# A change to a kernel

A Trainium2 kernel in Tile for eight cores. Each change is traced through the code before it is run; then its result is given, and at the end why.

## The inputs

From the reference program:

~~~python
D_MODEL = 1024
BATCH = 1
SEQ = 512
DEPTH = 4
N_MIXERS = 3
ATTN_HEADS = 16
ATTN_KV_HEADS = 2
ATTN_GROUP = ATTN_HEADS // ATTN_KV_HEADS
HEAD_DIM = 64
WINDOW = 128
QKV_DIM = (ATTN_HEADS + 2 * ATTN_KV_HEADS) * HEAD_DIM
CONV_WIDTH = 31
HGRN_EXPAND = 128
HGRN_HEADS = D_MODEL // HGRN_EXPAND
HGRN_KDIM = HGRN_EXPAND
HGRN_VDIM = D_MODEL // HGRN_HEADS
FORGET_DIM = HGRN_HEADS * HGRN_KDIM
HGRN_CHUNK = 64
D_FF = 4 * D_MODEL
NORM_EPS = 1e-6
N_ATTN_LAYERS = (DEPTH + 2) // 3
N_CONV_LAYERS = (DEPTH + 1) // 3
N_HGRN_LAYERS = DEPTH // 3
kernel_name = "hybrid_swa_conformer_hgrn2_trunk"
_drawn_inputs = setup_float32
def setup_float32(seed: int = 0) -> dict:
    key = jax.random.key(0)
    ks = jax.random.split(key, 24)
    nrm = lambda k, shape, s: jax.random.normal(k, shape, jnp.float32) * s
    D = D_MODEL
    return {
        "x": nrm(ks[0], (BATCH, SEQ, D), 1.0),
        "attn_w_qkv": nrm(ks[1], (N_ATTN_LAYERS, D, QKV_DIM), D ** -0.5),
        "attn_sinks": nrm(ks[2], (N_ATTN_LAYERS, ATTN_HEADS), 0.5),
        "attn_w_o": nrm(ks[3], (N_ATTN_LAYERS, ATTN_HEADS * HEAD_DIM, D), (ATTN_HEADS * HEAD_DIM) ** -0.5),
        "conv_w_pw1": nrm(ks[4], (N_CONV_LAYERS, D, 2 * D), D ** -0.5),
        "conv_b_pw1": nrm(ks[5], (N_CONV_LAYERS, 2 * D), 0.02),
        "conv_w_dw": nrm(ks[6], (N_CONV_LAYERS, CONV_WIDTH, D), CONV_WIDTH ** -0.5),
        "conv_b_dw": nrm(ks[7], (N_CONV_LAYERS, D), 0.02),
        "conv_ln_g": 1.0 + nrm(ks[8], (N_CONV_LAYERS, D), 0.02),
        "conv_ln_b": nrm(ks[9], (N_CONV_LAYERS, D), 0.02),
        "conv_w_pw2": nrm(ks[10], (N_CONV_LAYERS, D, D), D ** -0.5),
        "conv_b_pw2": nrm(ks[11], (N_CONV_LAYERS, D), 0.02),
        "hgrn_w_qfig": nrm(ks[12], (N_HGRN_LAYERS, D, 2 * FORGET_DIM + 2 * D), D ** -0.5),
        "hgrn_lower_bounds": nrm(ks[13], (DEPTH, FORGET_DIM), 0.1),
        "hgrn_norm_g": 1.0 + nrm(ks[14], (N_HGRN_LAYERS, D), 0.02),
        "hgrn_w_o": nrm(ks[15], (N_HGRN_LAYERS, D, D), D ** -0.5),
        "norm_mixer": 1.0 + nrm(ks[16], (DEPTH, D), 0.02),
        "norm_mlp": 1.0 + nrm(ks[17], (DEPTH, D), 0.02),
        "mlp_w1": nrm(ks[18], (DEPTH, D, D_FF), D ** -0.5),
        "mlp_w2": nrm(ks[19], (DEPTH, D_FF, D), D_FF ** -0.5),
        "final_norm": 1.0 + nrm(ks[20], (D,), 0.02),
    }
def setup_float32(seed=0):
    import zlib
    import numpy as np
    out = dict(_drawn_inputs(seed))
    spreads = {}
    factors = {'conv_b_pw1': 19.442,
     'conv_b_dw': 15.77,
     'conv_ln_g': 47.592,
     'conv_ln_b': 46.51,
     'conv_b_pw2': 27.377,
     'hgrn_lower_bounds': 8.0,
     'hgrn_norm_g': 31.217,
     'norm_mixer': 3.382,
     'final_norm': 25.106,
     'attn_sinks': 4.074,
     'norm_mlp': 3.638}
    for name, (base, spread) in spreads.items():
        noise = np.random.default_rng([zlib.crc32(name.encode()), seed]).standard_normal(out[name].shape)
        drawn = base * np.exp(spread * noise) if base else spread * noise
        out[name] = __import__('jax').numpy.asarray(drawn.astype(out[name].dtype))
    for name, factor in factors.items():
        out[name] = (out[name] * factor).astype(out[name].dtype)
    return out
def setup_inputs():
    return {k: jnp.asarray(v).astype(jnp.bfloat16) for k, v in setup_float32(0).items()}
~~~

## The kernel

This version passes the check below. Parts that the changes do not touch are left out, as marked.

~~~python
import math
import numpy as np
from concourse import mybir
import concourse.bass as bass
import concourse.tile as tile
AX = ("core_a", "core_b", "hbm")
BF = mybir.dt.bfloat16
F32 = mybir.dt.float32
ACT = mybir.ActivationFunctionType
ALU = mybir.AluOpType
NL = 4
EPS = 1e-6
GROUP = [list(range(8))]
AG = "R p f -> S p R f"
A2A = "R p S f -> S p R f"
NS = 4
T = 128
FFLOOR = math.exp(-9.7)
def input_shard_spec():
    return {
        "mlp_w1": (None, None, AX),
        "mlp_w2": (None, AX, None),
# ... lines 23 to 36 left out
def alibi_table():
    q = np.arange(128)[:, None]
    s = np.arange(256)[None, :]
    dist = 128 + q - s
    ok = (dist >= 0) & (dist < 128)
    t = np.zeros((8, 128, 512), np.float32)
    for h in range(16):
        slope = np.float32(2.0 ** (-8.0 * (h + 1) / 16))
        t[h // 2, :, (h % 2) * 256:(h % 2 + 1) * 256] = np.where(ok, -slope * dist.astype(np.float32), -1e30)
    return t
def bf_consts():
    import ml_dtypes
    c = np.zeros((128, 516), np.float32)
    c[:, 0:128] = np.eye(128)
    s = np.arange(128)[:, None]
    t = np.arange(128)[None, :]
    c[:, 128:256] = (s // 32 == t // 32) & (s <= t)
    c[:, 256:384] = 1.0 / 1024
    c[:, 384:512] = 1.0
    c[:, 512:516] = np.arange(128)[:, None] // 32 == np.arange(4)[None, :]
    return c.astype(ml_dtypes.bfloat16)
BIAS = 4.0
WARM = 11
def span(ap):
    es = mybir.dt.size(ap.dtype)
    ps, pn = ap.ap[0]
    off = ap.offset
    p0, f0 = off // ps, off % ps
    ext = sum((n - 1) * abs(st) for st, n in list(ap.ap)[1:])
    return ap.name, p0, p0 + pn, f0 * es, (f0 + ext + 1) * es
def cols(ap):
    n = 1
    for d in list(ap.shape)[1:]:
        n *= d
    return n
def in_psum(ap):
    return ap.space == bass.MemoryType.PSUM
class Op:
    __slots__ = ("i", "opts", "deps", "users", "s", "prio", "start", "done", "eng", "kind", "dur", "ndep", "ready", "inst", "rel", "after", "first")
class Plan:
    def __init__(self):
        self.ops, self.acc, self.s = [], {}, 0
    def add(self, opts, w, r, kind="op", dur=0.0, rel=0.0):
        o = Op()
        o.i, o.opts, o.s, o.kind, o.dur, o.rel = len(self.ops), opts, self.s, kind, dur, rel
        o.users, o.inst, o.after, o.first = [], None, [], False
        deps = {}
        pe = "pe" in opts
        for aps, wr in ((r, False), (w, True)):
            for ap in aps:
                n, p0, p1, f0, f1 = span(ap)
                bank = in_psum(ap)
                for (q0, q1, g0, g1, i, iw) in self.acc.get(n, ()):
                    hit = p0 < q1 and q0 < p1 and f0 < g1 and g0 < f1 or bank and pe != ("pe" in self.ops[i].opts)
                    if (wr or iw) and hit and i != o.i:
                        if kind == "load" and self.ops[i].kind == "load":
                            deps.update((d, True) for d in self.ops[i].deps)
                        else:
                            deps[i] = True
        for aps, wr in ((r, False), (w, True)):
            for ap in aps:
                n, p0, p1, f0, f1 = span(ap)
                lst = self.acc.setdefault(n, [])
                if wr:
                    lst[:] = [x for x in lst if not (p0 <= x[0] and x[1] <= p1 and f0 <= x[2] and x[3] <= f1)]
                lst.append((p0, p1, f0, f1, o.i, wr))
        o.deps = sorted(deps)
        for d in o.deps:
            self.ops[d].users.append(o.i)
        self.ops.append(o)
        return o
    @staticmethod
    def lat(a, b):
        if a.kind in ("send", "load"):
            return 0.0
        if a.eng == "pe":
            return 0.0 if b == "pe" else 0.2
        return 0.14
    def schedule(self):
        ops = self.ops
        for o in reversed(ops):
            c = min(c for c, _ in o.opts.values())
            tail = max((ops[u].prio for u in o.users), default=0.0)
            o.prio = c + tail + {"send": 0.7 + o.dur, "load": 2.0 + o.dur}.get(o.kind, 0.15)
            if o.first:
                o.prio = 1e4 - o.i
        for o in ops:
            o.ndep, o.ready = len(o.deps), o.rel
        free = {e: 0.0 for e in ("pe", "act", "dve", "pool", "sp")}
        pend = {e: [] for e in free}
        dma = 0.0
        for o in ops:
            if not o.ndep:
                for e in o.opts:
                    pend[e].append(o)
        order = []
        rank = lambda o: o.prio + BIAS * (NS - 1 - o.s)
        while len(order) < len(ops):
            best = None
            for e, lst in pend.items():
                if lst:
                    lst[:] = [o for o in lst if o.start is None] if e in ("act", "dve") else lst
                if not lst:
                    continue
                t = max(free[e], min(o.ready + o.opts[e][0] * 0.0 for o in lst))
                if best is None or t < best[0]:
                    best = (t, e)
            t, e = best
            o = max((o for o in pend[e] if o.ready <= t + 1e-9), key=rank)
            pend[e].remove(o)
            c = o.opts[e][0]
            o.start, o.eng = t, e
            free[e] = t + c
            o.done = t + c
            if o.kind == "send":
                dma = max(dma, t + c + 0.37) + o.dur
                o.done = dma + 0.3
            elif o.kind == "load":
                dma = max(dma, t + 1.4) + o.dur
                o.done = dma + 0.6
            order.append(o)
            for u in o.users:
                v = ops[u]
                v.ndep -= 1
                if not v.ndep:
                    v.ready = v.rel
                    for e2 in v.opts:
                        pend[e2].append(v)
                    for d in v.deps:
                        a = ops[d]
                        v.ready = max(v.ready, a.done + (0.14 if len(v.opts) > 1 and a.eng != "pe" and a.kind == "op" else self.lat(a, e2)))
        self.length = max(o.done for o in ops)
        return sorted(order, key=lambda o: (o.start, o.i))
class K:
    def __init__(self, tc, ins, outs):
        self.tc, self.nc, self.ins, self.out = tc, tc.nc, ins, outs[0]
    def run(self):
        tc = self.tc
        with (
            tc.sbuf_pool(name="per", bufs=1) as per,
            tc.psum_pool(name="ps", bufs=1) as ps,
            tc.manual_schedule(),
        ):
            self.per, self.psp = per, ps
            self.tiles, self.plan = {}, Plan()
            self.body()
    def p(self, shape, dt, name):
        if name not in self.tiles:
            self.tiles[name] = self.per.tile(shape, dt, name=name)
        return self.tiles[name]
    w = p
    def mm(self, lst, r, w):
        nc = self.nc
        cost = 0.0
        for out, l, rh, st, sp in lst:
            cost += cols(rh) * (4 if rh.dtype == F32 else 1) / 1950
        def fn():
            for out, l, rh, st, sp in lst:
                i = nc.tensor.matmul(out, lhsT=l, rhs=rh, start=st, stop=sp)
            return i
        return self.plan.add({"pe": (cost, fn)}, w, r)
    def tr(self, out, in_, ident):
        return self.plan.add({"pe": (0.07, lambda: self.nc.tensor.transpose(out, in_, ident))}, [out], [in_, ident])
    def act(self, out, in_, func, bias=None, scale=None, accum=None):
        kw = {k: v for k, v in (("bias", bias), ("scale", scale), ("accum_out", accum)) if v is not None}
        isap = lambda v: v is not None and not isinstance(v, float)
        cost = cols(out) / 1200 + 0.09 + 0.093 * sum(map(isap, (scale,))) + (0.05 if isap(bias) else 0) + (0.093 if accum is not None else 0)
        r = [in_] + [v for v in (bias, scale) if isap(v)]
        return self.plan.add({"act": (cost, lambda: self.nc.scalar.activation(out, in_, func, **kw))}, [out] + ([accum] if accum is not None else []), r)
    def dve_cost(self, out, ins, kind):
        n = cols(out)
        if any(in_psum(a) for a in ins + [out]):
            rate = 1
        else:
            b16 = all(a.dtype == BF for a in ins + [out])
            rate = {"ts": 4 if b16 else 2, "tt": 2 if b16 else 1, "stt": 1}[kind]
        return n / 960 / rate + 0.07
    def tt(self, out, a, b, op):
        return self.plan.add({"dve": (self.dve_cost(out, [a, b], "tt"), lambda: self.nc.vector.tensor_tensor(out, a, b, op=op))}, [out], [a, b])
    def stt(self, out, a, sc, b, op0, op1):
        r = [a, b] + ([] if isinstance(sc, float) else [sc])
        return self.plan.add({"dve": (self.dve_cost(out, [a, b], "stt") + 0.06, lambda: self.nc.vector.scalar_tensor_tensor(out, a, sc, b, op0=op0, op1=op1))}, [out], r)
    def ts(self, out, a, s1, s2, op0, op1=None):
        aps = [v for v in (s1, s2) if v is not None and not isinstance(v, float)]
        kw = {} if op1 is None else {"op1": op1}
        return self.plan.add({"dve": (self.dve_cost(out, [a], "ts") + 0.06 * len(aps), lambda: self.nc.vector.tensor_scalar(out, a, s1, s2, op0=op0, **kw))}, [out], [a] + aps)
    def dve(self, cost, fn, w, r):
        return self.plan.add({"dve": (cost, fn)}, w, r)
    def copy(self, out, in_, scale=None):
        nc = self.nc
        ap = scale is not None
        c_act = cols(out) / 1200 + 0.09 + (0.093 if ap else 0)
        c_dve = self.dve_cost(out, [in_], "ts") + (0.06 if ap else 0)
        f_act = (lambda: nc.scalar.activation(out, in_, ACT.Copy, scale=scale)) if ap else (lambda: nc.scalar.activation(out, in_, ACT.Copy))
        f_dve = (lambda: nc.vector.tensor_scalar(out, in_, scale, None, op0=ALU.mult)) if ap else (lambda: nc.vector.tensor_copy(out, in_))
        return self.plan.add({"act": (c_act, f_act), "dve": (c_dve, f_dve)}, [out], [in_] + ([scale] if ap else []))
    def memset(self, ap, v):
        return self.plan.add({"dve": (cols(ap) / 960 + 0.02, lambda: self.nc.vector.memset(ap, v))}, [ap], [])
    def load(self, out, in_, dur, eng="sp", rel=0.0):
        q = {"sp": self.nc.sync, "act": self.nc.scalar}[eng]
        return self.plan.add({eng: (max(0.57, dur) if eng == "sp" else 0.6, lambda: q.dma_start(out=out, in_=in_))}, [out], [], "load", dur, rel)
    def send(self, dst, src, pat, rearr=False, hold=None, join=None):
        k = self.used if join is None else self.held
        self.used += join is None
        kw = {"rearrange": pat} if rearr else {"repeat": pat}
        nb = 1
        for d in dst.shape:
            nb *= d
        dur = nb * mybir.dt.size(dst.dtype) / 360e3 + 0.01
        def fn():
            sem = self.slots[k]
            inc = self.cc.remote_dma_broadcast_einops(dst, src, remote_sem=sem, **kw)
            if hold is not None:
                hold.extend([k, inc, dst])
            elif join is not None:
                self.cc.wait_inc(sem, inc + join[1], acquire=[dst, join[2]])
            else:
                self.cc.wait_inc(sem, inc, acquire=[dst])
        if hold is not None:
            self.joined, self.held = dst, k
        return self.plan.add({"pool": (0.1, fn)}, [dst] if join is None else [dst, self.joined], [src], "send", dur)
    def proj(self, out, w, c0, c1, act):
        self.mm([(out, w[:, b, c0:c1], act[:, b, :], b == 0, b == 7) for b in range(8)], [w[:, :, c0:c1], act[:]], [out])
    def proj_tok(self, out, w, c0, c1, act):
        self.mm([(out, act[:, b, :], w[:, b, c0:c1], b == 0, b == 7) for b in range(8)], [w[:, :, c0:c1], act[:]], [out])
    def one(self, out, l, rh):
        self.mm([(out, l, rh, True, True)], [l, rh], [out])
    def setup(self):
        nc, ins = self.nc, self.ins
# ... lines 266 to 268 left out
        self.load(self.xt[0][:], xv[0], 0.73, "act")
        eye = nc.inline_tensor(consts[:, 0:128].copy())
        self.eye = self.p([128, 128], BF, "eye")
        self.load(self.eye[:], eye[:, :], 0.2, "act")
        self.ident = self.eye[:]
        pr0 = self.p([8, 128], BF, "pr0")
        self.load(pr0[:], ins["norm_mixer"][0, :].rearrange("(b f) -> b f", f=128), 0.05, "act")
# ... lines 276 to 284 left out
        pr1 = self.p([9, 128], BF, "pr1")
        self.plan.add({"act": (1.3, lambda: nc.scalar.add_instruction(mybir.InstLoadActFuncSet(name=nc.get_next_instruction_name(), act_func_set_id=6, engine=mybir.EngineType.Activation, ins=[], outs=[])))}, [], [])
        self.wq = {j: (self.p([128, 8, 128], BF, "wq"), self.p([128, 8, 128], BF, "wkv")) for j in range(2)}
        self.wo = {l: self.p([128, 8, 128], BF, f"wo{l % 2}") for l in range(NL)}
        self.w1 = {l: self.p([128, 8, 512], BF, f"w1{l % 2}") for l in range(NL)}
        self.w2 = {l: self.p([128, 4, 1024], BF, f"w2{l % 2}") for l in range(NL)}
        self.diag = self.p([128, 32, 128], BF, "dq")
        self.wqfig = self.diag[:].rearrange("p (b c) f -> p b (c f)", b=8)
        self.wpw1 = self.p([128, 8, 256], BF, "wpw1")
        self.load_mixer(0)
# ... lines 295 to 301 left out
        self.load(self.alibi[:], ab[bass.ds(pid, 1), :, :].rearrange("o p (h s) -> p (o h) s", h=2), 0.73)
        self.load(self.xt[3][:], xv[3], 0.73)
        self.load(self.x_own[:], ins["x"][0].rearrange("(n p) f -> p n f", p=128)[:, :, bass.ds(pid * 128, 128)], 0.7)
        self.load(pr1[0:4, :], ins["norm_mixer"][:, bass.ds(pid * 128, 128)], 0.05)
        self.load(pr1[4:8, :], ins["norm_mlp"][:, :], 0.05)
        self.load(pr1[8:9, :], ins["final_norm"][:].unsqueeze(0), 0.05)
        self.load_tail(0)
        self.load(self.cb[:], cb[:, :], 0.4)
        for o in self.plan.ops:
            if o.kind == "load":
                o.first = True
        self.epsc = self.p([128, 1], F32, "epsc")
        self.memset(self.epsc[:], EPS)
        self.kvT = [self.p([128, 512], (F32, BF)[j], f"kvT{j}") for j in range(2)]
        self.memset(self.kvT[0][64:128, :], 0.0)
        self.vx = [self.p([128, T], BF, f"vx{k}") for k in range(NS)]
        self.vt = self.p([128, NS, 192], BF, "vt")
        self.qT = [[self.p([128, 2, T], (F32, BF)[j], f"qT{k}{j}") for k in range(NS)] for j in range(2)]
        for k in range(NS):
            self.memset(self.qT[0][k][64:128, :, :], 0.0)
            self.memset(self.vx[k][0:64, :], 0.0)
        self.memset(self.vt[:], 0.0)
        self.onesf = self.p([128, 128], F32, "onesf")
        self.memset(self.onesf[:], 1.0)
        self.sinkf = self.p([128, 4], F32, "sinkf")
        xo = [self.p([128, 8, T], BF, f"xo{s}") for s in range(NS)]
        self.xb = [dict(o=xo[s], a=xo[s], m=self.p([128, 8, T], BF, f"xm{s}"), n=self.p([128, 8, T], BF, f"xn{s}")) for s in range(NS)]
        self.xr = [dict(m=self.p([128, T], BF, f"rm{s}"), n=self.p([128, T], BF, f"rn{s}")) for s in range(NS)]
        self.xc = [self.p([128, 2 * T], F32, f"xc{s}") for s in range(NS)]
        self.zeroed = []
        for s in range(NS):
            self.zeroed.append([self.memset(z[:], 0.0) for z in (self.xr[s]["m"], self.xr[s]["n"], self.xc[s])])
        self.copy(self.sinkf[:], self.sinkb[:])
        self.hres = [self.p([128, T], F32, f"hres{s}") for s in range(NS)]
        self.bk = [[self.psp.tile([128, 512], F32, name=f"bk{s}{k}") for k in range(2)] for s in range(NS)]
        pt = self.bk[0][1][:].bitcast(BF)
        self.g0 = self.p([128, 8], F32, "g0")
        self.tr(pt[:, 0:8], pr0[:], self.ident[0:8, 0:8])
        self.copy(self.g0[:], pt[:, 0:8])
        self.g = self.p([128, 9], F32, "g")
        self.pr1 = pr1
        u = self.p([128, 30 + 512], BF, "u")
        self.memset(u[:], 0.0)
        for k in range(WARM):
            self.one(self.bk[3][1][:], u[:, 0:128], u[:, 0:512])
            self.plan.ops[-1].first = True
    def setup_late(self):
        nc, V, ins, pid = self.nc, self.nc.vector, self.ins, self.pid
        pr2 = self.p([42, 128], BF, "pr2")
        for k, n in enumerate(["conv_b_dw", "conv_ln_g", "conv_ln_b", "conv_b_pw2", "hgrn_norm_g"]):
            self.load(pr2[k:k + 1, :], ins[n][0:1, :], 0.02, rel=14.0)
        self.load(pr2[5:9, :], ins["hgrn_lower_bounds"][:, :], 0.02, rel=14.0)
        for k in range(2):
            self.load(pr2[9 + k:10 + k, :], ins["conv_b_pw1"][0:1, bass.ds(pid * 128 + 1024 * k, 128)], 0.02, rel=14.0)
        self.load(pr2[11:42, :], ins["conv_w_dw"][0], 0.02, rel=14.0)
        for k in range(NS):
            self.memset(self.qT[1][k][64:128, :, :], 0.0)
        self.u = self.tiles["u"]
        self.kti = [self.p([128, 4, 4, 32], BF, f"kti{k}") for k in range(NS)]
        self.lf = [self.p([128, 4, 33], F32, f"lf{k}") for k in range(NS)]
        for k in range(NS):
            self.memset(self.kti[k][:], 0.0)
            self.memset(self.lf[k][:, :, 0:1], 0.0)
        self.bpad = [self.p([128, 4, 33], F32, f"bpad{k}") for k in range(NS)]
# ... lines 366 to 372 left out
        pt = self.bk[0][1][:].bitcast(BF)
        self.tr(pt[:, 0:42], pr2[:], self.ident[0:42, 0:42])
        self.c2 = self.p([128, 42], F32, "c2")
        c2 = self.c2
        self.copy(c2[:], pt[:, 0:42])
        self.d2 = self.p([128, 8], F32, "d2")
        d2 = self.d2
        self.ts(d2[:, 3:4], c2[:, 4:5], 128 ** -0.5, None, ALU.mult)
        lm = self.p([128, 8], F32, "lm")
        self.dve(0.08, lambda: V.tensor_reduce(lm[:, 0:1], c2[:, 5:9], axis=mybir.AxisListType.X, op=ALU.max), [lm[:, 0:1]], [c2[:, 5:9]])
        self.ts(lm[:, 1:2], lm[:, 0:1], -1.0, None, ALU.mult)
        self.act(lm[:, 2:6], c2[:, 5:9], ACT.Exp, bias=lm[:, 1:2], accum=lm[:, 6:7])
        self.dve(0.08, lambda: V.reciprocal(lm[:, 6:7], lm[:, 6:7]), [lm[:, 6:7]], [lm[:, 6:7]])
        self.tt(lm[:, 7:8], lm[:, 3:4], lm[:, 4:5], ALU.add)
        self.tt(lm[:, 7:8], lm[:, 7:8], lm[:, 6:7], ALU.mult)
        self.copy(d2[:, 4:5], lm[:, 7:8])
        self.ts(d2[:, 5:6], lm[:, 7:8], -1.0, 1.0, ALU.mult, ALU.add)
        self.ts(d2[:, 6:7], lm[:, 7:8], -1.0, FFLOOR, ALU.mult, ALU.add)
        for k in range(31):
            self.copy(self.diag[:, k, :], self.ident, scale=c2[:, 11 + k:12 + k])
    def load_mixer(self, l):
        ins, pid = self.ins, self.pid
        view = lambda ap: ap.rearrange("(b p) f -> p b f", p=128)
        rel = (0.0, 18.0, 55.0, 85.0)[l]
        if l % 3 == 0:
            src, wq = ins["attn_w_qkv"][l // 3], self.wq[l // 3]
            for w, lo, n, off, d in ((wq[0], 0, 128, pid * 128, 1.46), (wq[1], 0, 64, self.pid64 + 1024, 0.73), (wq[1], 64, 64, self.pid64 + 1152, 0.73)):
                self.load(w[:, :, lo:lo + n], view(src[:, bass.ds(off, n)]), d, rel=rel)
        else:
            src, w, n = (ins["conv_w_pw1"][0], self.wpw1[:], 2) if l == 1 else (ins["hgrn_w_qfig"][0], self.wqfig, 4)
            for k in range(n):
                self.load(w[:, :, 128 * k:128 * k + 128], view(src[:, bass.ds(pid * 128 + 1024 * k, 128)]), 1.46, rel=rel)
    def load_tail(self, l):
        ins = self.ins
        view = lambda ap: ap.rearrange("(b p) f -> p b f", p=128)
        rel = (0.0, 22.0, 60.0, 90.0)[l]
        src = (ins["attn_w_o"][0], ins["conv_w_pw2"][0], ins["hgrn_w_o"][0], ins["attn_w_o"][1])[l]
        for k in range(2):
            self.load(self.wo[l][:, 4 * k:4 * k + 4, :], view(src)[:, 4 * k:4 * k + 4, :], 0.73, rel=rel)
        v1, v2 = view(ins["mlp_w1"][l]), view(ins["mlp_w2"][l])
        for k in range(4):
            self.load(self.w1[l][:, 2 * k:2 * k + 2, :], v1[:, 2 * k:2 * k + 2, :], 0.73, rel=rel)
        for k in range(4):
            self.load(self.w2[l][:, k:k + 1, :], v2[:, k:k + 1, :], 0.73, rel=rel)
    def make_row(self, s, reg, dst, hold=None):
        sq = self.w([128, T], BF, f"sq{s}")
        self.act(sq[:], self.hres[s][:], ACT.Square)
        self.one(reg, self.ones, sq[:])
        row = self.w([1, T], BF, f"row{s}")
        self.copy(row[:], reg[0:1, :])
        self.send(dst[0:8, :], row[:], "R p f -> S (R p) f", hold=hold)
    def rstd_bc(self, s, rows, power, reg):
        self.one(reg, self.o1024, rows[:])
        r = self.w([128, T], F32, f"rstd{s}")
        self.act(r[:], reg, ACT.Ln, bias=self.epsc[:])
        self.act(r[:], r[:], ACT.Exp, scale=power)
        return r
    def rstd_col(self, s, rows, reg):
        if rows is not None:
            self.one(reg, rows[:], self.o1024[:, 0:1])
        r = self.w([128, 1], F32, f"rstdc{s}")
        self.act(r[:], reg, ACT.Ln, bias=self.epsc[:])
        self.act(r[:], r[:], ACT.Exp, scale=-0.5)
        return r
    def sigmoid(self, out, x):
        self.act(out, x, ACT.Exp, scale=-1.0)
        self.act(out, out, ACT.Ln, bias=1.0)
        self.act(out, out, ACT.Exp, scale=-1.0)
    def attn(self, j, s, act, rows):
        nc = self.nc
        V = nc.vector
# ... lines 444 to 497 left out
        u, c2 = self.u, self.c2
# ... lines 499 to 505 left out
        th = self.w([128, T], F32, f"th{s}")
# ... lines 507 to 522 left out
        m2 = self.w([128, T], F32, f"m2{s}")
# ... lines 524 to 533 left out
        th = self.w([128, T], F32, f"th{s}")
# ... lines 535 to 538 left out
    def hgrn(self, s, act, rows):
        V = self.nc.vector
# ... lines 541 to 549 left out
        qfs = self.w([128, 3 * T], F32, f"qfs{s}")
        th = self.w([128, 4, T], F32, f"part{s}")
# ... lines 552 to 555 left out
        self.copy(vt[:], b0[:, 384:512], scale=rc[:])
        self.sigmoid(th[:, 1, :], th[:, 1, :])
        x = self.w([128, T], F32, f"gs{s}")
        self.ts(x[:], th[:, 1, :], d2[:, 5:6], d2[:, 6:7], ALU.mult, ALU.max)
        lf = self.lf[s]
        self.act(lf[:, :, 1:33], x[:].rearrange("p (c t) -> p c t", t=32), ACT.Ln, bias=d2[:, 4:5])
        bp = self.bpad[s]
        fl = lambda a: a.rearrange("p c t -> p (c t)")
        self.dve(0.34, lambda: V.tensor_tensor_scan(fl(bp[:]), fl(self.smask[:]), fl(lf[:]), 0.0, op0=ALU.mult, op1=ALU.add), [bp[:]], [self.smask[:], lf[:]])
        k = self.w([128, T], F32, f"as{s}")
        self.ts(k[:], x[:], -1.0, d2[:, 5:6], ALU.mult, ALU.add)
        k3 = k[:].rearrange("p (c t) -> p c t", t=32)
        ch = lambda a: a[:].rearrange("p (c t) -> p c t", t=32)
        el = self.w([128, T], F32, f"th{s}")
        self.tt(ch(el), bp[:, :, 32:33].broadcast_to([128, 4, 32]), bp[:, :, 1:33], ALU.subtract)
        self.act(el[:], el[:], ACT.Exp)
        kl = self.w([128, T], BF, f"hkl{s}")
        self.tt(kl[:], k[:], el[:], ALU.mult)
        e0 = self.w([128, T], F32, f"z{s}")
        self.act(ch(e0), bp[:, :, 1:33], ACT.Exp)
        vm = self.w([128, 4, 128], BF, f"vm{s}")
        vb, cbc = vt[:].unsqueeze(1).broadcast_to([128, 4, 128]), self.chot.unsqueeze(2).broadcast_to([128, 4, 128])
        self.dve(0.6, lambda: V.tensor_tensor(vm[:], vb, cbc, op=ALU.mult), [vm[:]], [vt[:], self.chot])
        pt = b1[:].bitcast(BF)[:, 512:640]
        self.tr(pt, kl[:], self.ident)
        klT = self.w([128, 128], BF, f"hklT{s}")
        self.copy(klT[:], pt)
        self.one(b0[:], klT[:], vm[:].rearrange("p c v -> p (c v)"))
        for c in range(4):
            g = 4 * s + c
            src = b0[:, 128 * c:128 * c + 128]
            if g == 15:
                break
            if g == 0:
                self.copy(self.S[0][:], src)
            else:
                self.stt(self.S[g % 2][:], self.S[(g - 1) % 2][:], e0[:, 32 * c + 31:32 * c + 32], src, ALU.mult, ALU.add)
            self.copy(self.Sb[:, g + 1, :], self.S[g % 2][:])
        kti = self.kti[s]
        ek = self.w([128, 4, 4, 32], F32, f"hek{s % 2}")
        for i in range(4):
            m = 8 * (i + 1)
            self.tt(ek[:, i, :, 0:m], bp[:, :, 8 * i:8 * i + 1].broadcast_to([128, 4, m]), bp[:, :, 1:1 + m], ALU.subtract)
            self.act(ek[:, i, :, 0:m], ek[:, i, :, 0:m], ACT.Exp)
            self.tt(kti[:, i, :, 0:m], k3[:, :, 0:m], ek[:, i, :, 0:m], ALU.mult)
        e1 = self.w([128, T], F32, f"he1{s}")
        e14 = e1[:].rearrange("p (c i t) -> p c i t", c=4, i=4)
        self.tt(e14, bp[:, :, 1:33].rearrange("p c (i t) -> p c i t", i=4),
                bp[:, :, 0:32].rearrange("p c (i t) -> p c i t", i=4)[:, :, :, 0:1].broadcast_to([128, 4, 4, 8]), ALU.subtract)
        self.act(e1[:], e1[:], ACT.Exp)
        self.sigmoid(th[:, 0, :], th[:, 0, :])
        q = self.w([128, T], F32, f"m2{s}")
        self.tt(q[:], th[:, 0, :], qfs[:, 0:T], ALU.mult)
        qt = self.w([128, T], BF, f"hqt{s}")
        self.tt(qt[:], q[:], e1[:], ALU.mult)
        qb = self.w([128, T], BF, f"hqb{s}")
        self.tt(qb[:], q[:], e0[:], ALU.mult)
        at = b1[:, 0:128]
        atn = at.rearrange("p (c i t) -> p c i t", c=4, i=4)
        self.mm([(atn[:, :, i, :], kti[:, i, :, :].rearrange("p c t -> p (c t)"), ch(qt)[:, :, 8 * i:8 * i + 8], True, True) for i in range(4)],
                [kti[:], qt[:]], [at])
        ats = self.w([128, 128], BF, f"hat{s}")
        self.stt(ats[:], at, 1e30, self.cmask, ALU.min, ALU.mult)
        op = b1[:, 384:512]
        cs = [c for c in range(4) if 4 * s + c > 0]
        self.mm([(op, vt[:], ats[:], True, False)] + [(op[:, 32 * c:32 * c + 32], self.Sb[:, 4 * s + c, :], qb[:, 32 * c:32 * c + 32], False, c == 3) for c in cs],
                [vt[:], ats[:], self.Sb[:, 4 * s + cs[0]:4 * s + 4, :], qb[:]], [op])
        sq = self.w([128, T], BF, f"sq{s}")
        self.act(sq[:], op, ACT.Square, scale=1.0 / 128)
        pr = b0[:, 128:256]
        self.one(pr, self.ones, sq[:])
        rs = self.w([128, T], F32, f"rstd{s}")
        self.act(rs[:], pr, ACT.Ln, bias=self.epsc[:])
        self.act(rs[:], rs[:], ACT.Exp, scale=-0.5)
        self.sigmoid(th[:, 2, :], th[:, 2, :])
        sg = self.w([128, T], F32, f"hsg{s}")
        self.tt(sg[:], th[:, 2, :], qfs[:, 2 * T:3 * T], ALU.mult)
        self.tt(sg[:], sg[:], rs[:], ALU.mult)
        oT = self.w([128, T], BF, f"oT{s}")
        self.stt(oT[:], op, d2[:, 3:4], sg[:], ALU.mult, ALU.mult)
        self.send(self.xb[s]["o"][:], oT[:], AG)
    def start(self, s):
        b0, b1 = self.bk[s]
        xt, xn = self.xt[s], self.xb[s]["n"]
        pt = b0[:].bitcast(BF)
        for k in range(8):
            self.tr(pt[:, 128 * k:128 * k + 128], xt[:, 128 * k:128 * k + 128], self.ident)
        for k in range(2):
            p3 = pt[:, 512 * k:512 * k + 512].rearrange("p (b t) -> p b t", t=T)
            self.tt(xn[:, 4 * k:4 * k + 4, :], p3, self.g0[:, 4 * k:4 * k + 4].unsqueeze(2).broadcast_to([128, 4, T]), ALU.mult)
        junk = self.w([128, 4, T], F32, f"part{s}")[:].rearrange("p a t -> p (a t)").bitcast(BF)
        ss = self.w([128, 2], F32, f"ss{s}")
        self.act(junk, xt[:], ACT.Square, accum=ss[:, 0:1])
        self.act(ss[:, 1:2], ss[:, 0:1], ACT.Ln, bias=self.epsc[:], scale=1.0 / 1024)
        self.act(ss[:, 1:2], ss[:, 1:2], ACT.Exp, scale=-0.5)
        dgf = self.w([128, T], F32, f"z{s}")
        self.copy(dgf[:], self.ident, scale=ss[:, 1:2])
    def first_rstd(self, s):
        reg = self.bk[s][1][:, 0:T]
        self.one(reg, self.onesf[:], self.tiles[f"z{s}"][:])
        r = self.w([128, T], F32, f"rstd{s}")
        self.copy(r[:], reg)
        return r
    def residual(self, s):
        if s == 0:
            pt = self.bk[0][0][:].bitcast(BF)[:, 880:889]
            self.tr(pt, self.pr1[:], self.ident[0:9, 0:9])
            self.copy(self.g[:], pt)
        pt = self.bk[s][0][:].bitcast(BF)[:, 896:1024]
        self.tr(pt, self.x_own[:, s, :], self.ident)
        self.copy(self.hres[s][:], pt)
    def layer(self, l, s):
        xb, xr, h = self.xb[s], self.xr[s], self.hres[s]
        b0, b1 = self.bk[s]
        (lambda *a: self.attn(l // 3, *a), self.conv, self.hgrn, lambda *a: self.attn(l // 3, *a))[l](s, xb["n"], xr["n"] if l else None)
        if l == 0:
            self.residual(s)
        if l == 1:
            self.ts(h[:], h[:], self.c2[:, 3:4], None, ALU.add)
        hp = self.w([128, T], F32, f"hp{s}")
        self.copy(hp[:], h[:], scale=self.g[:, 4 + l:5 + l])
        y = b1[:, 256:384]
        self.proj(y, self.wo[l], 0, 128, xb["o"])
        hg = self.w([128, T], BF, f"hg{s}")
        self.stt(hg[:], y, self.g[:, 4 + l:5 + l], hp[:], ALU.mult, ALU.add)
        self.send(xb["m"][:], hg[:], AG)
        self.tt(h[:], y, h[:], ALU.add)
        hold = []
        self.make_row(s, b1[:, 384:512], xr["m"], hold)
        rl = self.w([128, 4 * T], BF, f"rl{s}")
        r = self.w([128, 4, T], BF, f"r{s}")
        for m2 in range(2):
            for m in (2 * m2, 2 * m2 + 1):
                self.proj((b0, b1)[m2][:, T * (m % 2):T * (m % 2) + T], self.w1[l], T * m, T * m + T, xb["m"])
            zz, rr = (b0, b1)[m2][:, 0:2 * T], rl[:, 2 * T * m2:2 * T * m2 + 2 * T]
            self.plan.add({"act": (0.31, lambda rr=rr, zz=zz: self.nc.scalar.activation(rr, zz, ACT.Relu)),
                           "dve": (0.34, lambda rr=rr, zz=zz: self.nc.vector.tensor_scalar(rr, zz, 0.0, None, op0=ALU.max))}, [rr], [zz])
            self.tt(r[:, 2 * m2:2 * m2 + 2, :].rearrange("p a t -> p (a t)"), rr, rr, ALU.mult)
        parts = self.w([128, 4, T], F32, f"part{s}")[:].rearrange("p a t -> p (a t)").bitcast(BF).rearrange("p (a t) -> p a t", t=T)
        for o4 in range(2):
            z = (b0, b1)[o4]
            self.mm([(z[:, 128 * o:128 * o + 128], self.w2[l][:, b, (4 * o4 + o) * 128:(4 * o4 + o) * 128 + 128], r[:, b, :], b == 0, b == 3) for o in range(4) for b in range(4)],
                    [self.w2[l][:, :, 512 * o4:512 * o4 + 512], r[:]], [z[:]])
            for k in range(2):
                self.copy(parts[:, 4 * o4 + 2 * k:4 * o4 + 2 * k + 2, :].rearrange("p a t -> p (a t)"), z[:, 256 * k:256 * k + 256])
        self.send(xb["a"][:], parts, A2A, True, join=hold)
        gc = l + 1 if l < NL - 1 else 8
        r2 = self.rstd_bc(s, xr["m"], -1.0, b1[:, 0:T])
        hp = self.w([128, T], F32, f"hp{s}")
        self.copy(hp[:], h[:], scale=self.g[:, gc:gc + 1])
        y = b0[:, 128:256]
        self.mm([(y, self.ident, xb["a"][:, b, :], b == 0, b == 7) for b in range(8)], [self.ident, xb["a"][:]], [y])
        t = self.w([128, T], F32, f"ms{s}")
        self.tt(t[:], y, r2[:], ALU.mult)
        hg = self.w([128, T], BF, f"hg{s}")
        self.stt(hg[:], t[:], self.g[:, gc:gc + 1], hp[:], ALU.mult, ALU.add)
        if l < NL - 1:
            self.send(xb["n"][:], hg[:], AG)
        self.tt(h[:], h[:], t[:], ALU.add)
        if l == NL - 1:
            pt = b1[:].bitcast(BF)[:, 0:128]
            self.tr(pt, hg[:], self.ident)
            ht = self.w([128, T], BF, f"oT{s}")
            self.copy(ht[:], pt)
            self.send(xb["n"][:], ht[:], AG)
        self.make_row(s, b1[:, 256:384], xr["n"])
    def finish(self, s):
        xb, xr = self.xb[s], self.xr[s]
        rc = self.rstd_col(s, xr["n"], self.bk[s][1][:, 0:1])
        o = self.xt[s][:].rearrange("p (r f) -> p r f", f=128)
        src = xb["n"]
        for k in range(2):
            self.copy(o[:, 4 * k:4 * k + 4, :], src[:, 4 * k:4 * k + 4, :], scale=rc[:])
        dst = self.out[0, T * s:T * s + T, :]
        self.plan.add({"sp": (0.6, lambda: self.nc.sync.dma_start(out=dst, in_=self.xt[s][:]))}, [], [o], "load", 0.73)
    def body(self):
        pl = self.plan
        self.used = 0
        self.setup()
# ... lines 735 to 756 left out
        with self.tc.collective(replica_groups=GROUP, shared_outs=bufs, sems=self.used) as cc:
            self.cc, self.slots = cc, list(cc.sems)
            anchor = None
            for o in order:
                o.inst = o.opts[o.eng][1]()
                for z in o.after:
                    self.tc.add_manual_dep(o.inst.ins, z.inst.ins.name, mybir.DependencyInfo(mybir.DependencyClass.Sync, mybir.DependencyReason.DATA), reason="zeroed")
                if o.kind == "load" and o.rel > 0 and anchor is not None:
                    self.tc.add_manual_dep(o.inst.ins, anchor.ins.name, mybir.DependencyInfo(mybir.DependencyClass.Sync, mybir.DependencyReason.DATA), reason="pace")
                if o.eng == "pe":
                    anchor = o.inst
def kernel(tc, ins, outs):
    K(tc, ins, outs).run()
~~~

## The check

Each version is built for the chip and then run in the instruction-level simulator with its race detector on. The run must end, and the outputs must be finite and agree with the reference within bounds. A version can fail by a data race, a semaphore race, a deadlock, NaN or inf, wrong values, a read of memory that it has not written, or a refusal by the build. The simulator fills memory that was never written with NaN and refuses most reads of bytes that still belong to an earlier tile. Tile gives a tile its slot at its first write; tiles of one tag take their slots in the order in which the code first writes them, while other ready work may be reordered; a deadlock over slots is found when the kernel is built. The race detector takes semaphore waits and drains, with what follows from them, as order. Queue order serves between TensorE's matmuls and transposes, except in the row-tile case below; on another engine it does not order a compute instruction's write after an earlier compute instruction's read, whatever the distance. It also counts as data races, when nothing orders them, two engines on one PSUM bank and 32-partition quadrant, reads included; two matmuls from different row tiles of one tiling mode into one bank and quadrant; and two Pool instructions in which different Q7 cores both read or both write the same 16 partitions, the cores being counted from each operand's start partition. A wait on an engine's compute instruction covers its earlier compute instructions. Most reads of SBUF or PSUM bytes last written under another tensor's name are refused, padding included.

## Change 1, to the kernel above

~~~diff
--- before.py
+++ after.py
@@ -134,15 +134,17 @@
         while len(order) < len(ops):
             best = None
             for e, lst in pend.items():
-                if lst:
-                    lst[:] = [o for o in lst if o.start is None] if e in ("act", "dve") else lst
+                lst[:] = [o for o in lst if o.start is None]
                 if not lst:
                     continue
-                t = max(free[e], min(o.ready + o.opts[e][0] * 0.0 for o in lst))
-                if best is None or t < best[0]:
-                    best = (t, e)
-            t, e = best
-            o = max((o for o in pend[e] if o.ready <= t + 1e-9), key=rank)
+                t = max(free[e], min(o.ready for o in lst))
+                if best is not None and t >= best[0]:
+                    continue
+                fit = [o for o in lst if o.ready <= t + 1e-9]
+                fit = [o for o in fit if len(o.opts) == 1 or all(max(free[f], o.ready) + o.opts[f][0] >= t + o.opts[e][0] - 1e-9 for f in o.opts)]
+                if fit:
+                    best = (t, e, max(fit, key=rank))
+            t, e, o = best
             pend[e].remove(o)
             c = o.opts[e][0]
             o.start, o.eng = t, e
@@ -230,11 +232,22 @@
         f_act = (lambda: nc.scalar.activation(out, in_, ACT.Copy, scale=scale)) if ap else (lambda: nc.scalar.activation(out, in_, ACT.Copy))
         f_dve = (lambda: nc.vector.tensor_scalar(out, in_, scale, None, op0=ALU.mult)) if ap else (lambda: nc.vector.tensor_copy(out, in_))
         return self.plan.add({"act": (c_act, f_act), "dve": (c_dve, f_dve)}, [out], [in_] + ([scale] if ap else []))
-    def memset(self, ap, v):
-        return self.plan.add({"dve": (cols(ap) / 960 + 0.02, lambda: self.nc.vector.memset(ap, v))}, [ap], [])
+    def memset(self, ap, v, first=False):
+        if first:
+            return self.plan.add({"dve": (cols(ap) / 1920 + 0.02, lambda: self.nc.vector.memset(ap, v))}, [ap], [])
+        return self.plan.add({"pool": (cols(ap) / 1200 + 0.04, lambda: self.nc.gpsimd.memset(ap, v))}, [ap], [])
+    def tt2(self, out, a, b, op):
+        n = cols(out)
+        return self.plan.add({"dve": (self.dve_cost(out, [a, b], "tt"), lambda: self.nc.vector.tensor_tensor(out, a, b, op=op)),
+                              "pool": (n / 480 + 0.15, lambda: self.nc.gpsimd.tensor_tensor(out, a, b, op=op))}, [out], [a, b])
+    def prescale(self, out, h, g):
+        o = self.copy(out, h, scale=g)
+        gb = g.broadcast_to([128, cols(out)])
+        o.opts["pool"] = (cols(out) / 480 + 0.15, lambda: self.nc.gpsimd.tensor_tensor(out, h, gb, op=ALU.mult))
+        return o
     def load(self, out, in_, dur, eng="sp", rel=0.0):
         q = {"sp": self.nc.sync, "act": self.nc.scalar}[eng]
-        return self.plan.add({eng: (max(0.57, dur) if eng == "sp" else 0.6, lambda: q.dma_start(out=out, in_=in_))}, [out], [], "load", dur, rel)
+        return self.plan.add({eng: ((max(0.57, dur) if not rel else 2 * dur) if eng == "sp" else 0.6, lambda: q.dma_start(out=out, in_=in_))}, [out], [], "load", dur, rel)
     def send(self, dst, src, pat, rearr=False, hold=None, join=None):
         k = self.used if join is None else self.held
         self.used += join is None
@@ -311,7 +324,7 @@
             if o.kind == "load":
                 o.first = True
         self.epsc = self.p([128, 1], F32, "epsc")
-        self.memset(self.epsc[:], EPS)
+        self.memset(self.epsc[:], EPS, True)
         self.kvT = [self.p([128, 512], (F32, BF)[j], f"kvT{j}") for j in range(2)]
         self.memset(self.kvT[0][64:128, :], 0.0)
         self.vx = [self.p([128, T], BF, f"vx{k}") for k in range(NS)]
@@ -322,7 +335,7 @@
             self.memset(self.vx[k][0:64, :], 0.0)
         self.memset(self.vt[:], 0.0)
         self.onesf = self.p([128, 128], F32, "onesf")
-        self.memset(self.onesf[:], 1.0)
+        self.memset(self.onesf[:], 1.0, True)
         self.sinkf = self.p([128, 4], F32, "sinkf")
         xo = [self.p([128, 8, T], BF, f"xo{s}") for s in range(NS)]
         self.xb = [dict(o=xo[s], a=xo[s], m=self.p([128, 8, T], BF, f"xm{s}"), n=self.p([128, 8, T], BF, f"xn{s}")) for s in range(NS)]
@@ -341,7 +354,7 @@
         self.g = self.p([128, 9], F32, "g")
         self.pr1 = pr1
         u = self.p([128, 30 + 512], BF, "u")
-        self.memset(u[:], 0.0)
+        self.memset(u[:], 0.0, True)
         for k in range(WARM):
             self.one(self.bk[3][1][:], u[:, 0:128], u[:, 0:512])
             self.plan.ops[-1].first = True
@@ -388,8 +401,10 @@
         self.copy(d2[:, 4:5], lm[:, 7:8])
         self.ts(d2[:, 5:6], lm[:, 7:8], -1.0, 1.0, ALU.mult, ALU.add)
         self.ts(d2[:, 6:7], lm[:, 7:8], -1.0, FFLOOR, ALU.mult, ALU.add)
-        for k in range(31):
-            self.copy(self.diag[:, k, :], self.ident, scale=c2[:, 11 + k:12 + k])
+        for k in range(0, 31, 2):
+            n = min(2, 31 - k)
+            out, a, b = self.diag[:, k:k + n, :], self.ident.unsqueeze(1).broadcast_to([128, n, 128]), c2[:, 11 + k:11 + k + n].unsqueeze(2).broadcast_to([128, n, 128])
+            self.plan.add({"pool": (n * 128 / 480 + 0.15, lambda out=out, a=a, b=b: self.nc.gpsimd.tensor_tensor(out, a, b, op=ALU.mult))}, [out], [self.ident, c2[:]])
     def load_mixer(self, l):
         ins, pid = self.ins, self.pid
         view = lambda ap: ap.rearrange("(b p) f -> p b f", p=128)
@@ -595,21 +610,21 @@
         ek = self.w([128, 4, 4, 32], F32, f"hek{s % 2}")
         for i in range(4):
             m = 8 * (i + 1)
-            self.tt(ek[:, i, :, 0:m], bp[:, :, 8 * i:8 * i + 1].broadcast_to([128, 4, m]), bp[:, :, 1:1 + m], ALU.subtract)
+            self.tt2(ek[:, i, :, 0:m], bp[:, :, 8 * i:8 * i + 1].broadcast_to([128, 4, m]), bp[:, :, 1:1 + m], ALU.subtract)
             self.act(ek[:, i, :, 0:m], ek[:, i, :, 0:m], ACT.Exp)
-            self.tt(kti[:, i, :, 0:m], k3[:, :, 0:m], ek[:, i, :, 0:m], ALU.mult)
+            self.tt2(kti[:, i, :, 0:m], k3[:, :, 0:m], ek[:, i, :, 0:m], ALU.mult)
         e1 = self.w([128, T], F32, f"he1{s}")
         e14 = e1[:].rearrange("p (c i t) -> p c i t", c=4, i=4)
-        self.tt(e14, bp[:, :, 1:33].rearrange("p c (i t) -> p c i t", i=4),
+        self.tt2(e14, bp[:, :, 1:33].rearrange("p c (i t) -> p c i t", i=4),
                 bp[:, :, 0:32].rearrange("p c (i t) -> p c i t", i=4)[:, :, :, 0:1].broadcast_to([128, 4, 4, 8]), ALU.subtract)
         self.act(e1[:], e1[:], ACT.Exp)
         self.sigmoid(th[:, 0, :], th[:, 0, :])
         q = self.w([128, T], F32, f"m2{s}")
-        self.tt(q[:], th[:, 0, :], qfs[:, 0:T], ALU.mult)
+        self.tt2(q[:], th[:, 0, :], qfs[:, 0:T], ALU.mult)
         qt = self.w([128, T], BF, f"hqt{s}")
         self.tt(qt[:], q[:], e1[:], ALU.mult)
         qb = self.w([128, T], BF, f"hqb{s}")
-        self.tt(qb[:], q[:], e0[:], ALU.mult)
+        self.tt2(qb[:], q[:], e0[:], ALU.mult)
         at = b1[:, 0:128]
         atn = at.rearrange("p (c i t) -> p c i t", c=4, i=4)
         self.mm([(atn[:, :, i, :], kti[:, i, :, :].rearrange("p c t -> p (c t)"), ch(qt)[:, :, 8 * i:8 * i + 8], True, True) for i in range(4)],
@@ -629,7 +644,7 @@
         self.act(rs[:], rs[:], ACT.Exp, scale=-0.5)
         self.sigmoid(th[:, 2, :], th[:, 2, :])
         sg = self.w([128, T], F32, f"hsg{s}")
-        self.tt(sg[:], th[:, 2, :], qfs[:, 2 * T:3 * T], ALU.mult)
+        self.tt2(sg[:], th[:, 2, :], qfs[:, 2 * T:3 * T], ALU.mult)
         self.tt(sg[:], sg[:], rs[:], ALU.mult)
         oT = self.w([128, T], BF, f"oT{s}")
         self.stt(oT[:], op, d2[:, 3:4], sg[:], ALU.mult, ALU.mult)
@@ -673,7 +688,7 @@
         if l == 1:
             self.ts(h[:], h[:], self.c2[:, 3:4], None, ALU.add)
         hp = self.w([128, T], F32, f"hp{s}")
-        self.copy(hp[:], h[:], scale=self.g[:, 4 + l:5 + l])
+        self.prescale(hp[:], h[:], self.g[:, 4 + l:5 + l])
         y = b1[:, 256:384]
         self.proj(y, self.wo[l], 0, 128, xb["o"])
         hg = self.w([128, T], BF, f"hg{s}")
@@ -688,9 +703,11 @@
             for m in (2 * m2, 2 * m2 + 1):
                 self.proj((b0, b1)[m2][:, T * (m % 2):T * (m % 2) + T], self.w1[l], T * m, T * m + T, xb["m"])
             zz, rr = (b0, b1)[m2][:, 0:2 * T], rl[:, 2 * T * m2:2 * T * m2 + 2 * T]
-            self.plan.add({"act": (0.31, lambda rr=rr, zz=zz: self.nc.scalar.activation(rr, zz, ACT.Relu)),
+            r2 = r[:, 2 * m2:2 * m2 + 2, :].rearrange("p a t -> p (a t)")
+            self.plan.add({"act": (0.27, lambda rr=rr, zz=zz: self.nc.scalar.activation(rr, zz, ACT.Relu)),
                            "dve": (0.34, lambda rr=rr, zz=zz: self.nc.vector.tensor_scalar(rr, zz, 0.0, None, op0=ALU.max))}, [rr], [zz])
-            self.tt(r[:, 2 * m2:2 * m2 + 2, :].rearrange("p a t -> p (a t)"), rr, rr, ALU.mult)
+            self.plan.add({"act": (0.27, lambda rr=rr, r2=r2: self.nc.scalar.activation(r2, rr, ACT.Square)),
+                           "dve": (0.2, lambda rr=rr, r2=r2: self.nc.vector.tensor_tensor(r2, rr, rr, op=ALU.mult))}, [r2], [rr])
         parts = self.w([128, 4, T], F32, f"part{s}")[:].rearrange("p a t -> p (a t)").bitcast(BF).rearrange("p (a t) -> p a t", t=T)
         for o4 in range(2):
             z = (b0, b1)[o4]
@@ -702,7 +719,7 @@
         gc = l + 1 if l < NL - 1 else 8
         r2 = self.rstd_bc(s, xr["m"], -1.0, b1[:, 0:T])
         hp = self.w([128, T], F32, f"hp{s}")
-        self.copy(hp[:], h[:], scale=self.g[:, gc:gc + 1])
+        self.prescale(hp[:], h[:], self.g[:, gc:gc + 1])
         y = b0[:, 128:256]
         self.mm([(y, self.ident, xb["a"][:, b, :], b == 0, b == 7) for b in range(8)], [self.ident, xb["a"][:]], [y])
         t = self.w([128, T], F32, f"ms{s}")
~~~

### Trace

1. The hunks in order.
 - The scheduler loop now filters every pending list and adds a `fit` test.
 - `memset` moves to Pool unless `first` is given; `tt2` (DVE or Pool) and `prescale` (adds a Pool option) are new; `load` costs change when `rel` is set.
 - `epsc`, `onesf` and `u` keep DVE through `True`.
 - The `diag` build becomes 16 Pool products over pairs of taps.
 - In `hgrn`, the `ek`, `kti`, `e1`, `q`, `qb` and `sg` products use `tt2`.
 - `hp` uses `prescale` twice.
 - The MLP square gains an ACT option through the name `r2`.
 - No pool tag, buffer, shape, semaphore count or PSUM bank is added.

2. Scheduler: can `best` stay None, so that `t, e, o = best` fails? Take the pending op m with the smallest ready time and the engine g on which it finishes first. On g, `t = max(free[g], m.ready)`, so m is in the first `fit`. The second filter compares finish times, and m passes because g is its best engine. Some engine always offers an op. An op on two lists leaves the others through `o.start is None`, now for Pool as well. A consumer's ready time is at least its producer's `done`, so sorting by `(start, i)` still emits producers first.

3. `prescale`: `o.opts["pool"]` is added after `plan.add`, but `schedule` reads `opts` later and the deps already hold `h` and `g`. `hp`, `h` and `self.g` are fp32 SBUF tiles; `gb` is a step-0 broadcast [128, 128]. Pool has no PSUM operand here.

4. `tt2` in `hgrn`: could a PSUM operand reach Pool? `bp`, `ek`, `k3`, `e1`, `th`, `qfs`, `e0` and `qb` all come from `self.w`, or are `self.bpad` and `self.kti`, hence SBUF. Products that read `op` or `at` stay `stt` on DVE. For i = 0, m = 8: out [128, 4, 8], first input broadcast over 8, second `bp[:, :, 1:9]`. For i = 3, m = 32: `1:33`, inside 33. `e14` is [128, 4, 4, 8] on all three operands, as it was on DVE. All start at partition 0. Writers of `qfs` are in left-out lines, but its names did not move.

5. `diag`: k = 0 gives n = 2 and taps 0–1; k = 14 gives taps 14–15; k = 30 gives n = 1 and tap 30. `c2[:, 11+k : 11+k+n]` ends at 42, the width of `c2`. The product is `ident` times the per-partition tap, the same value in bf16. The hgrn load into the same tile `dq` still depends on the conv readers through the plan.

6. The square: `r2` in the loop is bound by a default argument in each lambda, so the later `r2 = self.rstd_bc(...)` does not disturb it. It writes the same half of `r` from the same half of `rl`. `Square` is already used on ACT. This place raises nothing.

7. `zeroed`: the memsets of `rm`, `rn` and `xc` now sit on Pool, the queue of the sends. The `o.after` loop adds a Sync dependency from certain ops to these memsets; which ops is in the left-out lines. The Pool memsets have no inputs. Their sum is about 8 us by the plan's costs (among them `vt` at 0.68, four `kti` at 0.47, eight `qT` at 0.25), and the first send needs an attention output, so emission order holds. How a same-engine Sync edge is lowered is not shown, and nothing is rested on it.

8. Pool against Pool: do two new Pool instructions have different Q7 cores writing the same 16 partitions, with cores counted from the operand's start? Lines: `self.memset(self.kvT[0][64:128, :], 0.0)`, `self.memset(self.qT[0][k][64:128, :, :], 0.0)`, and in `setup_late` `self.memset(self.qT[1][k][64:128, :, :], 0.0)`. These start at partition 64, so core 0 writes 64–79, core 1 writes 80–95, core 3 writes 112–127. The full ones, `self.memset(self.vt[:], 0.0)`, `rm`, `rn`, `xc` and `self.kti[k][:]`, start at 0, so core 4 writes 64–79 and core 7 writes 112–127. The `vx[k][0:64]` memsets use cores 0–3 on 0–63 and agree with the full ones.

9. Does something order the two kinds? They write different tiles, so the plan records no dep and no data dependency joins them; tile dependency tracking has nothing to turn into a semaphore. All have empty read lists and are ready at time 0, so they stand close together on Pool whatever the rank order. Queue position does not help: the Trainium skill's GPSIMD reference states that consecutive Pool instructions are not a barrier between Q7 cores, and that a core starts the next one once its own share is done. The check counts different cores writing the same 16 partitions as a race, and since it counts two reads as well, it does not look at whether the bytes agree. So `qT0[k][64:128]` against `vt[:]` (core 0 against core 4 on 64–79) meets the condition. A wait that the builder adds by itself between unrelated Pool instructions would close it; no printed line asks for one. Before the change all of these ran on DVE, where no such rule applies.

10. Queue deadlock: Pool now carries compute among the sends. The emitted order is topological and each Pool op follows its producers in it, so no instruction waits on a later one of its own queue. The remaining reordering is identical on all cores, since the plan does not depend on `pid`.

11. Weighing: arithmetic, shapes, scheduler and operand legality close. The one open place is the set of Pool memsets that start at partition 64 beside those that start at 0, unordered on every schedule the plan can give, early in the run. The forecast is a data race there, with doubt left because the builder may separate such Pool instructions itself.

Verdict before the run: it fails with a data race (chance of passing: 46 in 100).

### Result

The version passed the check.

## Why change 1 passed

A near version was refused by the build:

~~~text
AssertionError: scalar_tensor_tensor: in0 and in1 cannot both be in PSUM; an instruction reads at most one non-scalar input from PSUM (copy one to SBUF first)
~~~

From that version to this one:

~~~diff
--- before.py
+++ after.py
@@ -705,8 +705,8 @@
             zz, rr = (b0, b1)[m2][:, 0:2 * T], rl[:, 2 * T * m2:2 * T * m2 + 2 * T]
             r2 = r[:, 2 * m2:2 * m2 + 2, :].rearrange("p a t -> p (a t)")
-            def relu_sq(rr=rr, zz=zz, r2=r2):
-                self.nc.scalar.activation(rr, zz, ACT.Relu)
-                return self.nc.scalar.activation(r2, rr, ACT.Square)
-            self.plan.add({"act": (0.62, relu_sq), "dve": (0.4, lambda zz=zz, r2=r2: self.nc.vector.scalar_tensor_tensor(r2, zz, 0.0, zz, op0=ALU.max, op1=ALU.mult))}, [r2, rr], [zz])
+            self.plan.add({"act": (0.27, lambda rr=rr, zz=zz: self.nc.scalar.activation(rr, zz, ACT.Relu)),
+                           "dve": (0.34, lambda rr=rr, zz=zz: self.nc.vector.tensor_scalar(rr, zz, 0.0, None, op0=ALU.max))}, [rr], [zz])
+            self.plan.add({"act": (0.27, lambda rr=rr, r2=r2: self.nc.scalar.activation(r2, rr, ACT.Square)),
+                           "dve": (0.2, lambda rr=rr, r2=r2: self.nc.vector.tensor_tensor(r2, rr, rr, op=ALU.mult))}, [r2], [rr])
         parts = self.w([128, 4, T], F32, f"part{s}")[:].rearrange("p a t -> p (a t)").bitcast(BF).rearrange("p (a t) -> p a t", t=T)
         for o4 in range(2):
~~~

The easiest place to break was the MLP activation, where the operand `zz` is a slice of `b0` or `b1`, tiles made by `self.psp.tile`, so it lies in PSUM. The near version's DVE option was `scalar_tensor_tensor(r2, zz, 0.0, zz, op0=ALU.max, op1=ALU.mult)`: `zz` stands as in0 and in1, and the build's message refuses exactly that. The PSUM page gives the reason on the chip: of two PSUM tensor inputs, VectorE reads the second as zeros and reports no error.

This version splits the work. The first op reads `zz` once, by `tensor_scalar(rr, zz, 0.0, None, op0=ALU.max)` or an ACT `Relu`, and writes `rr`, a slice of the SBUF tile `rl`. The second squares `rr` with `tensor_tensor(r2, rr, rr, op=ALU.mult)` or `Square`; both inputs are SBUF. The plan records `[rr]` as written, then read.

The other risk is the new Pool work. No printed `tt2` or `prescale` operand is in PSUM. The Pool memsets at partition 64 and at partition 0 do put different Q7 cores on the same partitions, yet the run reported no race there; the printed lines do not show whether an order existed between them or what supplied it.

The trace in hindsight. Step 11 went wrong. Step 9 said rightly of the memsets at 64 and at 0 that "no data dependency joins them"; step 11 took that for "unordered on every schedule the plan can give". The core arithmetic of step 8 holds (core 0 against core 4 on 64–79), but whether the builder places a wait between such Pool instructions was assumed, and step 11 forecast a data race on it although step 9 had named that wait as what would close the matter. Printed code shows no such wait; only the run shows that the pairs were ordered or otherwise not reported.

Step 6 was too brief. It checked the name `r2` and the halves, and ended "This place raises nothing", without asking in which memory `zz` and `rr` lie. `self.psp.tile` for `self.bk` and `self.w` for `rl` settle that before any run. Step 7's sum of about 8 us was not shown to matter.

To carry over. When an elementwise step on a matmul result is fused or split for VectorE, count the tensor inputs in PSUM of its VectorE option: at most one is allowed, and squaring the PSUM slice directly with itself counts as two.
